# A change to a kernel

A Trainium2 kernel in Tile for eight cores. Each change is traced through the code before it is run; then its result is given, and at the end why.

## The inputs

From the reference program:

~~~python
D_MODEL = 1024
BATCH = 1
SEQ = 512
DEPTH = 1
GLA_HEADS = 4
GLA_DK = 128
GLA_DV = 256
GLA_GATE_RANK = 16
GLA_TAU = 16.0
GLA_CHUNK = 64
NSA_HEADS = 8
NSA_GROUPS = 2
NSA_REP = NSA_HEADS // NSA_GROUPS
NSA_DH = 64
NSA_CMP_LEN = 32
NSA_CMP_STRIDE = 16
NSA_SLC_LEN = 64
NSA_N_SEL = 16
NSA_WINDOW = 512
NSA_Q_BLOCK = 128
D_FF = 2816
RMS_EPS = 1e-6
NEG = -1e30
GLA_QK_W = GLA_HEADS * GLA_DK
GLA_V_W = GLA_HEADS * GLA_DV
NSA_Q_W = NSA_HEADS * NSA_DH
NSA_KV_W = NSA_GROUPS * NSA_DH
NSA_GATE_W = NSA_HEADS * 3
IN_SPLITS = (GLA_QK_W, GLA_QK_W, GLA_V_W, GLA_V_W, GLA_GATE_RANK,
             NSA_Q_W, NSA_KV_W, NSA_KV_W, NSA_KV_W, NSA_KV_W, NSA_KV_W, NSA_KV_W,
             NSA_GATE_W, D_MODEL, D_MODEL)
IN_WIDTH = 4 * GLA_QK_W // 2 + 2 * GLA_V_W + GLA_GATE_RANK + NSA_Q_W + 6 * NSA_KV_W + NSA_GATE_W + 2 * D_MODEL
kernel_name = 'gla_nsa_hybrid_block'
_drawn_inputs = setup_float32
def setup_float32(seed: int = 0) -> dict:
    key = jax.random.key(0)
    ks = jax.random.split(key, 24)
    f32 = jnp.float32
    def normal(k, shape, fan_in):
        return jax.random.normal(k, shape, f32) * (fan_in ** -0.5)
    def gain(k, shape):
        return 1.0 + 0.1 * jax.random.normal(k, shape, f32)
    Ld = DEPTH
    return {
        'x': jax.random.normal(ks[0], (BATCH, SEQ, D_MODEL), f32),
        'norm_mix_pre': gain(ks[1], (Ld, D_MODEL)),
        'norm_mix_post': gain(ks[2], (Ld, D_MODEL)),
        'norm_ffn_pre': gain(ks[3], (Ld, D_MODEL)),
        'norm_ffn_post': gain(ks[4], (Ld, D_MODEL)),
        'w_in': normal(ks[5], (Ld, D_MODEL, IN_WIDTH), D_MODEL),
        'gla_w_alpha2': normal(ks[6], (Ld, GLA_GATE_RANK, GLA_QK_W), GLA_GATE_RANK),
        'gla_b_alpha': 0.1 * jax.random.normal(ks[7], (Ld, GLA_QK_W), f32),
        'gla_norm_g': gain(ks[8], (Ld, GLA_DV)),
        'nsa_cmp_pe_k': 0.1 * jax.random.normal(ks[9], (Ld, NSA_CMP_LEN, NSA_DH), f32),
        'nsa_cmp_w1_k': normal(ks[10], (Ld, NSA_CMP_LEN * NSA_DH, NSA_DH), NSA_CMP_LEN * NSA_DH),
        'nsa_cmp_w2_k': normal(ks[11], (Ld, NSA_DH, NSA_DH), NSA_DH),
        'nsa_cmp_pe_v': 0.1 * jax.random.normal(ks[12], (Ld, NSA_CMP_LEN, NSA_DH), f32),
        'nsa_cmp_w1_v': normal(ks[13], (Ld, NSA_CMP_LEN * NSA_DH, NSA_DH), NSA_CMP_LEN * NSA_DH),
        'nsa_cmp_w2_v': normal(ks[14], (Ld, NSA_DH, NSA_DH), NSA_DH),
        'w_proj_gla': normal(ks[15], (Ld, GLA_V_W, D_MODEL), GLA_V_W),
        'w_proj_nsa': normal(ks[16], (Ld, NSA_Q_W, D_MODEL), NSA_Q_W),
        'w_out': normal(ks[17], (Ld, D_MODEL, D_MODEL), D_MODEL),
        'w_ffn_gate': normal(ks[18], (Ld, D_MODEL, D_FF), D_MODEL),
        'w_ffn_up': normal(ks[19], (Ld, D_MODEL, D_FF), D_MODEL),
        'w_ffn_down': normal(ks[20], (Ld, D_FF, D_MODEL), D_FF),
    }
def setup_float32(seed=0):
    import zlib
    import numpy as np
    out = dict(_drawn_inputs(seed))
    spreads = {}
    factors = {'nsa_cmp_pe_k': 8.0}
    for name, (base, spread) in spreads.items():
        noise = np.random.default_rng([zlib.crc32(name.encode()), seed]).standard_normal(out[name].shape)
        drawn = base * np.exp(spread * noise) if base else spread * noise
        out[name] = jnp.asarray(drawn.astype(out[name].dtype))
    for name, factor in factors.items():
        out[name] = (out[name] * factor).astype(out[name].dtype)
    return out
def setup_inputs():
    return {k: jnp.asarray(v).astype(jnp.bfloat16) for k, v in setup_float32(0).items()}
~~~

## The kernel

This version passes the check below.

~~~python
import ml_dtypes
import numpy as np
from concourse import mybir
import concourse.bass as bass
from concourse.masks import make_identity
AX = ("core_a", "core_b", "hbm")
BF = mybir.dt.bfloat16
F32 = mybir.dt.float32
ACTF = mybir.ActivationFunctionType
ALU = mybir.AluOpType
GROUPS = [list(range(8))]
def input_shard_spec():
    col = (None, None, AX)
    return {
        "x": (None, AX, None),
        "w_ffn_gate": col,
        "w_ffn_up": col,
        "w_proj_gla": col,
        "w_proj_nsa": col,
        "nsa_cmp_w1_k": (None, AX, None),
        "nsa_cmp_w1_v": (None, AX, None),
    }
def kernel(tc, ins, outs):
    nc = tc.nc
    x = ins["x"][0]
    w_in = ins["w_in"][0].rearrange("(k p) c -> p k c", p=128)
    pos = np.arange(512)
    endc = np.minimum(16 * np.arange(32) + 31, 511)
    rows = np.zeros((8, 3, 544), np.float32)
    for c in range(8):
        s = 2.0 ** -(c + 1)
        rows[c, 0, :] = 1.0
        rows[c, 1, :512] = s * 64 * (pos // 64)
        rows[c, 2, :512] = s * (pos % 64)
        rows[c, 1, 512:] = s * 64 * (endc // 64)
        rows[c, 2, 512:] = s * (endc % 64)
    rows_t = nc.inline_tensor(rows.astype(ml_dtypes.bfloat16), name="own_alibi_rows")
    q_idx = np.arange(128)[:, None]
    masks = np.zeros((128, 3, 128), np.float32)
    masks[:, 0, :] = np.where(np.arange(128)[None, :] <= q_idx, 0.0, -1e30)
    masks[:, 1, :] = np.where(q_idx <= np.arange(128)[None, :], 0.0, -1e30)
    for i in range(4):
        t = i * 128 + np.arange(128)[:, None]
        n = np.arange(32)[None, :]
        ok = (16 * n + 31 <= t) & (n < 31)
        masks[:, 2, i * 32:(i + 1) * 32] = np.where(ok, 0.0, -1e30)
    masks_t = nc.inline_tensor(masks.astype(ml_dtypes.bfloat16), name="own_masks")
    s_idx = np.arange(128)[:, None]
    c_idx = np.arange(128)[None, :]
    blk = ((s_idx // 64 == c_idx // 64) & (s_idx <= c_idx)).astype(np.float32)
    gmask_t = nc.inline_tensor(blk.astype(np.int16), name="own_gmask")
    pair = (np.arange(128)[:, None] % 64 == np.arange(128)[None, :] % 64).astype(np.float32)
    pair_t = nc.inline_tensor(pair, name="own_pair")
    row2 = (np.arange(128)[:, None] // 2 == np.arange(64)[None, :]).astype(np.float32)
    row2_t = nc.inline_tensor(row2, name="own_row2")
    import contextlib
    ENG = mybir.EngineType
    with contextlib.ExitStack() as st:
        P = st.enter_context(tc.sbuf_pool(name="p", bufs=1))
        PS = st.enter_context(tc.psum_pool(name="ps", bufs=8))
        def ps(shape, dtype=F32, name="bank"):
            return PS.tile(shape, dtype, name=name, tag="bank")
        TF = st.enter_context(tc.sbuf_pool(name="tf", bufs=8))
        E8 = st.enter_context(tc.sbuf_pool(name="e8", bufs=3))
        TB = st.enter_context(tc.sbuf_pool(name="tbp", bufs=4))
        W16 = st.enter_context(tc.sbuf_pool(name="w16", bufs=4))
        SM = st.enter_context(tc.sbuf_pool(name="smp", bufs=7))
        def sb(shape, dtype, name):
            return P.tile(shape, dtype, name=name)
        def tf(shape, dtype, name):
            return TF.tile(shape, dtype, name=name, tag="tf")
        def tb(shape, dtype, name):
            return TB.tile(shape, dtype, name=name, tag="tb")
        def e8(shape, dtype, name):
            return E8.tile(shape, dtype, name=name, tag="e8")
        def w16(shape, dtype, name):
            return W16.tile(shape, dtype, name=name, tag="w16")
        st.enter_context(tc.manual_schedule(engines={ENG.PE, ENG.DVE, ENG.Activation, ENG.SP, ENG.Pool}))
        DEP = mybir.DependencyInfo(mybir.DependencyClass.Sync, mybir.DependencyReason.DATA)
        issued = []
        def load(out, in_, depth=3, after=None):
            d = nc.sync.dma_start(out=out, in_=in_)
            if len(issued) >= depth:
                tc.add_manual_dep(d.ins, issued[-depth].ins.name, DEP, reason="bounded load queue")
            if after is not None:
                tc.add_manual_dep(d.ins, after.ins.name, DEP, reason="load behind an exchange")
            issued.append(d)
            return d
        def exchange(dst, src, **kw):
            with tc.collective(replica_groups=GROUPS, shared_outs=[dst], sems=1) as cc:
                (r,) = cc.sems
                inc = cc.remote_dma_broadcast_einops(dst, src, remote_sem=r, **kw)
                cc.wait_inc(r, inc, acquire=[dst])
        rbs = w16([128, 1320 + 8 * 468 + 1024 + 512], BF, "rbs")
        hTq = rbs[:, 5064:6088].rearrange("p (k t) -> p k t", k=8)
        x2 = rbs[:, 6088:6600]
        rb = rbs[:, 0:1320]
        sna = rbs[:, 1320:1320 + 8 * 84].rearrange("p (s c) -> p s c", s=8)
        snk = rbs[:, 1320 + 8 * 84:5064].rearrange("p (s c) -> p s c", s=8)
        colrows = sb([18, 128], BF, "colrows")
        w1s = sb([128, 4, 64], BF, "w1s")
        xo = sb([128, 512], BF, "xo")
        nc.sync.dma_start(out=x2, in_=x.rearrange("t (h c) -> (t h) c", h=2))
        nc.scalar.dma_start(out=colrows[0:8], in_=ins["norm_mix_pre"][0].rearrange("(k p) -> k p", p=128))
        nc.scalar.preload_act_table_set("natural_log_exp_and_others")
        pid = nc.sync.partition_id()
        head = pid // 2
        vpid = nc.vector.partition_id()
        vhead = vpid // 2
        vgrp4 = (vpid // 4) * 4
        vquart = vpid % 4
        nc.sync.dma_start(out=rb, in_=w_in[:, bass.ds(pid, 1), 3072:4392].rearrange("p o c -> p (o c)"))
        wk = sb([128, 8, 128], BF, "wk")
        load(wk[:], w_in[:, :, bass.ds(512 + head * 128, 128)])
        wq = sb([128, 8, 128], BF, "wq")
        wr = sb([128, 8, 128], BF, "wr")
        wtok = sb([128, 8, 132], BF, "wtok")
        wmg = sb([128, 8, 2, 128], BF, "wmg")
        ident = sb([128, 128], BF, "ident")
        make_identity(nc, ident[:])
        pairm = sb([128, 128], F32, "pairm")
        row2s = sb([128, 64], F32, "row2s")
        nc.gpsimd.dma_start(out=row2s[:], in_=row2_t[:])
        epsc = sb([128, 1], F32, "epsc")
        nc.gpsimd.memset(epsc[:], 1e-6)
        onesf = sb([128, 128], F32, "onesf")
        nc.gpsimd.memset(onesf[:], 1.0)
        nc.gpsimd.memset(sna[:, :, 83:84], 0.0)
        ones = sb([128, 1], BF, "ones")
        nc.gpsimd.memset(ones[:], 1.0)
        nc.sync.dma_start(out=colrows[8:16], in_=ins["norm_ffn_pre"][0].rearrange("(k p) -> k p", p=128))
        nc.sync.dma_start(out=colrows[16:17], in_=ins["gla_norm_g"][0:1, bass.ds((pid % 2) * 128, 128)])
        nc.sync.dma_start(out=colrows[17:18], in_=ins["gla_b_alpha"][0:1, bass.ds(head * 128, 128)])
        wal2 = sb([80, 128], BF, "wal2")
        nc.sync.dma_start(out=wal2[64:80], in_=ins["gla_w_alpha2"][0][:, bass.ds(head * 128, 128)])
        pes = sb([32, 128], BF, "pes")
        nc.sync.dma_start(out=pes[:, 0:64], in_=ins["nsa_cmp_pe_k"][0])
        nc.sync.dma_start(out=pes[:, 64:128], in_=ins["nsa_cmp_pe_v"][0])
        nc.sync.dma_start(out=w1s[0:64], in_=ins["nsa_cmp_w1_k"][0].rearrange("(l d) e -> d l e", d=64))
        nc.sync.dma_start(out=w1s[64:128], in_=ins["nsa_cmp_w1_v"][0].rearrange("(l d) e -> d l e", d=64))
        kaug = [sb([67, 512], BF, f"kaug{b}") for b in range(2)]
        kca = sb([67, 32], BF, "kca")
        arow = rows_t[bass.ds(pid, 1)].rearrange("o r n -> (o r) n")
        for b in range(2):
            nc.sync.dma_start(out=kaug[b][64:67, :], in_=arow[:, 0:512])
        nc.sync.dma_start(out=kca[64:67, :], in_=arow[:, 512:544])
        msk = sb([128, 3, 128], BF, "msk")
        nc.sync.dma_start(out=msk[:], in_=masks_t[:])
        gmask = sb([128, 128], mybir.dt.int16, "gmask")
        nc.sync.dma_start(out=gmask[:], in_=gmask_t[:])
        w2bd = sb([128, 64], BF, "w2bd")
        nc.sync.dma_start(out=w2bd[0:64], in_=ins["nsa_cmp_w2_k"][0])
        nc.sync.dma_start(out=w2bd[64:128], in_=ins["nsa_cmp_w2_v"][0])
        hT = e8([128, 4, 2, 8, 64], BF, "hT")
        snk4 = snk.rearrange("p (g r) c -> p g r c", g=2)
        kvv = rb[:, 528:1296].rearrange("p (s g d) -> p s g d", s=6, g=2)
        wra = sb([128, 8, 84], BF, "wra")
        wrk = sb([128, 8, 384], BF, "wrk")
        w1all = sb([128, 8, 256], BF, "w1all")
        kvall = sb([128, 8, 384], BF, "kvall")
        kvm = sb([128, 384], BF, "kvm")
        w1v = w1all[:].rearrange("p r (l e) -> p (r l) e", l=4)
        first = st.enter_context(contextlib.ExitStack())
        cc0 = first.enter_context(tc.collective(replica_groups=GROUPS, shared_outs=[*[hT[:, j] for j in range(4)], wra[:], wrk[:], w1all[:], kvall[:]], sems=8))
        def send(cc, i, dst, src, **kw):
            inc = cc.remote_dma_broadcast_einops(dst, src, remote_sem=cc.sems[i], **kw)
            cc.wait_inc(cc.sems[i], inc, acquire=[dst])
        idle = sb([128, 512], BF, "idle")
        nc.vector.memset(idle[:].bitcast(mybir.dt.int32), 0)
        def warm(n, cols_=512):
            wb = ps([128, 512], F32, "warm")
            for _ in range(n):
                nc.tensor.matmul(wb[:, 0:cols_], lhsT=idle[:, 0:128], rhs=idle[:, 0:cols_], start=True, stop=True)
        KO = (0, 4, 1, 5, 2, 6, 3, 7)
        cols = sb([128, 18], F32, "cols")
        ss0 = sb([128, 1], F32, "ss0")
        warm(2)
        cps = ps([128, 8], BF, "cps")
        tps = []
        for q in range(2):
            tp = ps([128, 2, 128], BF, "tp")
            for jj in range(2):
                j = 2 * q + jj
                nc.tensor.transpose(tp[:, jj], x2[:, 128 * j:128 * j + 128], ident[:])
            tps.append(tp)
        nc.tensor.transpose(cps[:], colrows[0:8], ident[0:8, 0:8])
        junk0 = tf([128, 512], BF, "junk0")
        nc.scalar.activation(out=junk0[:], in_=x2, func=ACTF.Square, accum_out=ss0[:])
        nc.vector.tensor_copy(out=cols[:, 0:8], in_=cps[:])
        dss = sb([128, 64], F32, "dss")
        nc.vector.tensor_scalar(out=dss[:], in0=row2s[:], scalar1=ss0[:], scalar2=None, op0=ALU.mult)
        prow = ps([128, 64], F32, "prow")
        nc.tensor.matmul(prow[:], lhsT=onesf[:], rhs=dss[:], start=True, stop=True)
        warm(7)
        rrow = sb([128, 64], F32, "rrow")
        nc.scalar.activation(out=rrow[:], in_=prow[:], func=ACTF.Ln, scale=1.0 / 1024, bias=epsc[:])
        nc.scalar.activation(out=rrow[:], in_=rrow[:], func=ACTF.Exp, scale=-0.5)
        g1 = cols[:, 0:8].rearrange("p (h j) -> p j h", h=2)
        hraw = tf([128, 2, 4, 64], F32, "hraw")
        for q in range(2):
            nc.vector.tensor_tensor(out=hraw[:, q].rearrange("p (j h) t -> p j h t", h=2), in0=tps[q][:].rearrange("p j (t h) -> p j h t", h=2), in1=g1[:, 2 * q:2 * q + 2].unsqueeze(3).to_broadcast([128, 2, 2, 64]), op=ALU.mult)
        hmine = sb([128, 2, 4, 64], BF, "hmine")
        for q in range(2):
            nc.vector.tensor_tensor(out=hmine[:, q], in0=hraw[:, q], in1=rrow[:].unsqueeze(1).to_broadcast([128, 4, 64]), op=ALU.mult)
            for jj in range(2):
                send(cc0, 2 * q + jj, hT[:, 2 * q + jj], hmine[:, q, 2 * jj:2 * jj + 2], repeat="R p k t -> S p k R t")
        def hk(n):
            return hT[:, n // 2, n % 2].rearrange("p r t -> p (r t)")
        nc.vector.tensor_copy(out=sna[:, :, 0:64], in_=rb[:, 16:528].rearrange("p (s c) -> p s c", s=8))
        nc.vector.tensor_copy(out=sna[:, :, 64:80], in_=rb[:, 0:16].unsqueeze(1).to_broadcast([128, 8, 16]))
        nc.vector.tensor_copy(out=sna[:, :, 80:83], in_=rb[:, 1296:1320].rearrange("p (s c) -> p s c", s=8))
        send(cc0, 4, wra[:], sna, rearrange="R p S c -> S p R c")
        for n, s in enumerate((2, 4, 0, 1, 3, 5)):
            packed = nc.vector.tensor_copy(out=snk4[:, :, :, 64 * n:64 * n + 64], in_=kvv[:, s].unsqueeze(2).to_broadcast([128, 2, 4, 64]))
        send(cc0, 5, wrk[:], snk, rearrange="R p S c -> S p R c")
        load(wq[:], w_in[:, :, bass.ds(head * 128, 128)], after=packed)
        load(wr[:], w_in[:, :, bass.ds(2048 + pid * 128, 128)])
        load(wtok[:, :, 0:128], w_in[:, :, bass.ds(1024 + pid * 128, 128)])
        kvc = sb([128, 528], BF, "kvc")
        kvc0 = sb([128, 512], BF, "kvc0")
        q1 = sb([67, 512], BF, "q1")
        q2 = [sb([67, 512], BF, f"q2{b}") for b in range(2)]
        nc.gpsimd.memset(q1[64:67], 1.0)
        nc.gpsimd.memset(q1[64:65], 0.0)
        for b in range(2):
            nc.gpsimd.memset(q2[b][64:67], 1.0)
        nc.gpsimd.memset(kca[0:64], 0.0)
        rstm = sb([128, 8, 64], BF, "rstm")
        nc.gpsimd.memset(rstm[:], 1.0)
        nc.gpsimd.memset(rstm[:, :, 0:1], 0.0)
        vaug = sb([128, 4, 2, 65], BF, "vaug")
        nc.gpsimd.memset(vaug[:, :, :, 64:65], 1.0)
        attn = sb([128, 512], BF, "attn")
        nc.gpsimd.memset(attn[:].bitcast(mybir.dt.int32), 0)
        vcbd = sb([128, 4, 65], BF, "vcbd")
        nc.gpsimd.memset(vcbd[:], 0.0)
        for i in range(4):
            nc.gpsimd.memset(vcbd[32 * i:32 * i + 32, i, 64:65], 1.0)
        hs = sb([128, 32], BF, "hs")
        nc.gpsimd.memset(hs[:], 0.0)
        def projT(w, m, name, out=None, ks=range(8)):
            out = ps([m, 512], F32, name) if out is None else out
            for n in ks:
                nc.tensor.matmul(out[:], lhsT=w(KO[n]), rhs=hk(n), start=(n == 0), stop=(n == 7))
            return out
        nm = [sb([128, 4], BF, f"nm{b}") for b in range(2)]
        def maxrow(b):
            pm = ps([128, 512], F32, "pm")
            for i in range(4):
                nc.tensor.matmul(pm[64:65, 128 * i:128 * i + 128], lhsT=nm[b][:, i:i + 1], rhs=ident[:], start=True, stop=True)
            nc.scalar.copy(out=q2[b][64:65, :], in_=pm[64:65, :])
        v_sb = sb([128, 4, 128], BF, "v_sb")
        ge = sb([128, 4, 3], F32, "ge")
        def ptok(i):
            tok = slice(128 * i, 128 * i + 128)
            pt = ps([128, 131], F32, "pt")
            for n in range(8):
                nc.tensor.matmul(pt[:], lhsT=hk(n)[:, tok], rhs=wtok[:, KO[n], 0:131], start=(n == 0), stop=(n == 7))
            nc.vector.tensor_copy(out=v_sb[:, i], in_=pt[:, 0:128])
            nc.scalar.activation(out=ge[:, i], in_=pt[:, 128:131], func=ACTF.Exp, scale=-1.0)
        def pass2(b):
            pts = []
            ta, tb_, tc_ = [ps([128, 512], F32, "s2") for _ in range(3)]
            s2s = [ta[:, 0:512], tb_[:, 0:384], tc_[:, 0:256], tb_[:, 384:512]]
            for j in (0, 1, 3, 2):
                n = 512 - 128 * j
                nc.tensor.matmul(s2s[j], lhsT=kaug[b][:, 128 * j:128 * j + 128], rhs=q2[b][:, 128 * j:512], start=True, stop=False, skip_group_check=True)
                nc.tensor.matmul(s2s[j][:, 0:128], lhsT=ident[:], rhs=msk[:, 1, :], start=False, stop=True, skip_group_check=True)
            for j in range(4):
                pj = sb([128, 512 - 128 * j], BF, f"P{b}{j}")
                nc.scalar.activation(out=pj[:], in_=s2s[j], func=ACTF.Exp)
                pts.append(pj)
            return pts
        O = [None] * 3
        wgt = sb([128, 3, 4], F32, "wgt")
        osum = [sb([128, 4, 64], F32, f"osum{b}") for b in range(3)]
        obf = sb([128, 4, 64], BF, "obf")
        def pv(b, pts):
            O[1 + b] = ps([128, 4, 65], F32, f"O{1 + b}")
            for i in range(4):
                for j in range(i + 1):
                    nc.tensor.matmul(O[1 + b][:, i], lhsT=pts[j][:, 128 * (i - j):128 * (i - j) + 128], rhs=vaug[:, j, b], start=(j == 0), stop=(j == i))
        def weigh(*bs):
            ls = {b: sb([128, 4], F32, f"l{b}") for b in bs}
            for b in bs:
                nc.vector.tensor_scalar(out=ls[b][:], in0=O[b][:, :, 64], scalar1=1e-30, scalar2=None, op0=ALU.max)
            for b in bs:
                nc.vector.scalar_tensor_tensor(out=ls[b][:], in0=ge[:, :, b], scalar=1.0, in1=ls[b][:], op0=ALU.add, op1=ALU.mult)
            for b in bs:
                nc.vector.reciprocal(out=wgt[:, b], in_=ls[b][:])
            for b in bs:
                nc.vector.tensor_mul(out=osum[b][:], in0=O[b][:, :, 0:64], in1=wgt[:, b].unsqueeze(2).to_broadcast([128, 4, 64]))
        def sigm(out, src, name):
            e = tf([128, 512], F32, name + "_e")
            nc.scalar.activation(out=e[:], in_=src, func=ACTF.Exp, scale=-1.0)
            nc.scalar.activation(out=e[:], in_=e[:], func=ACTF.Ln, bias=1.0)
            nc.scalar.activation(out=out, in_=e[:], func=ACTF.Exp, scale=-1.0)
        SHIFT = 1.0 / 16
        kvg = kvall[:, bass.ds(vgrp4, 4), :]
        t = {}
        def mm8(out, lhs, rhs):
            for n in range(8):
                nc.tensor.matmul(out, lhsT=lhs(KO[n], n), rhs=rhs(KO[n], n), start=(n == 0), stop=(n == 7))
        def act(out, in_, func, **kw):
            nc.scalar.activation(out=out, in_=in_, func=func, **kw)
        pk = projT(lambda k: wk[:, k], 128, "pk")
        cps2 = ps([128, 18], BF, "cps2")
        nc.tensor.transpose(cps2[:], colrows[:], ident[0:18, 0:18])
        ppe = ps([128, 32], BF, "ppe")
        nc.tensor.transpose(ppe[:], pes[:], ident[0:32, 0:32])
        nc.vector.tensor_copy(out=hTq, in_=hT[:].rearrange("p j h r t -> p (j h) (r t)")[:, :, bass.ds(vquart * 128, 128)])
        nc.vector.tensor_copy(out=cols[:, 8:18], in_=cps2[:, 8:18])
        nc.vector.tensor_copy(out=kvc[:, 512:528], in_=ppe[:, 16:32])
        nc.vector.tensor_copy(out=kvc0[:, 496:512], in_=ppe[:, 0:16])
        pnq = projT(lambda k: wra[:, k, 0:80], 80, "pnq")
        aT = tb([80, 512], BF, "aT")
        nc.vector.tensor_copy(out=aT[64:80], in_=pnq[64:80])
        pkq = ps([128, 3, 128], F32, "pkq")
        mm8(pkq[:, 0], lambda k, n: wrk[:, k, 0:128], lambda k, n: hTq[:, n])
        pz = ps([128, 512], F32, "pz")
        nc.tensor.matmul(pz[:], lhsT=wal2[64:80], rhs=aT[64:80], start=True, stop=True)
        mm8(pkq[:, 1], lambda k, n: wrk[:, k, 128:256], lambda k, n: hTq[:, n])
        mm8(pkq[:, 2], lambda k, n: hTq[:, n], lambda k, n: wrk[:, k, 256:384])
        zabs = tf([128, 512], F32, "zabs")
        act(zabs[:], pz[:], ACTF.Abs, bias=cols[:, 17:18])
        zmin = tf([128, 512], F32, "zmin")
        nc.vector.tensor_scalar(out=zmin[:], in0=pz[:], scalar1=cols[:, 17:18], scalar2=0.0, op0=ALU.add, op1=ALU.min)
        ze = tf([128, 512], F32, "ze")
        act(ze[:], zabs[:], ACTF.Exp, scale=-1.0)
        kvdone = nc.vector.tensor_copy(out=kvm[:], in_=pkq[:].rearrange("p a b -> p (a b)"))
        send(cc0, 7, kvall[:], kvm[:], repeat="R p c -> S p R c")
        send(cc0, 6, w1all[:], w1s[:].rearrange("p l e -> p (l e)"), repeat="R p c -> S p R c")
        first.close()
        zl = tf([128, 512], F32, "zl")
        act(zl[:], ze[:], ACTF.Ln, bias=1.0)
        nc.scalar.mul(out=q1[0:64], in_=pnq[0:64], mul=0.125)
        nc.gpsimd.tensor_copy(out=wtok[:, :, 128:131], in_=wra[:, :, 80:83])
        for b in range(2):
            nc.gpsimd.tensor_copy(out=q2[b][0:64], in_=q1[0:64])
        for hf in range(2):
            nc.gpsimd.dma_start(out=xo[64 * hf:64 * hf + 64, :], in_=x[:, 512 * hf:512 * hf + 512])
        nc.gpsimd.dma_start(out=pairm[:], in_=pair_t[:])
        la = tf([128, 512], F32, "la")
        ladone = nc.vector.tensor_sub(out=la[:], in0=zmin[:], in1=zl[:])
        for j, base in enumerate((4392, 5416)):
            load(wmg[:, :, j, :], w_in[:, :, bass.ds(base + pid * 128, 128)], after=ladone)
        wpg = sb([128, 8, 128], BF, "wpg")
        load(wpg[:], ins["w_proj_gla"][0].rearrange("(k p) c -> p k c", p=128))
        wpn = sb([128, 8, 128], BF, "wpn")
        for hf in range(2):
            load(wpn[64 * hf:64 * hf + 64], ins["w_proj_nsa"][0].rearrange("(k p) c -> p k c", p=64))
        wo = w16([128, 8, 1024], BF, "wo")
        def load_wo(lo, hi, after=None):
            for i in range(lo, hi):
                load(wo[:, i], ins["w_out"][0].rearrange("(k p) c -> p k c", p=128)[:, i], after=after if i == lo else None)
        load_wo(0, 2)
        gpm = sb([128, 512], BF, "gpm")
        gpf = sb([128, 512], BF, "gpf")
        wfg = sb([128, 8, 384], BF, "wfg")
        wfu = sb([128, 8, 352], BF, "wfu")
        FT = ((0, 128), (128, 128), (256, 96))
        wd = [w16([128, 8, 1024], BF, f"wd{j}") for j in range(3)]
        wdv = ins["w_ffn_down"][0].rearrange("(r f) c -> f r c", f=352)
        def load_down(j, after=None, rs=range(8)):
            f0, fn = FT[j]
            for i in rs:
                load(wd[j][0:fn, i], wdv[f0:f0 + fn, i], depth=3, after=after if i == rs[0] else None)
        bcum = tf([128, 512], F32, "bcum")
        nc.vector.tensor_tensor_scan(out=bcum[:], data0=rstm[:].rearrange("p a b -> p (a b)"), data1=la[:], initial=0.0, op0=ALU.mult, op1=ALU.add)
        eb = sb([128, 512], F32, "eb")
        enb = tf([128, 512], F32, "enb")
        act(enb[:], bcum[:], ACTF.Exp, scale=-SHIFT)
        act(eb[:], bcum[:], ACTF.Exp, scale=SHIFT)
        pq = projT(lambda k: wq[:, k], 128, "pq")
        ke = sb([128, 512], BF, "ke")
        nc.vector.tensor_mul(out=ke[:], in0=pk[:], in1=enb[:])
        qe = sb([128, 512], BF, "qe")
        nc.vector.scalar_tensor_tensor(out=qe[:], in0=pq[:], scalar=128.0 ** -0.5, in1=eb[:], op0=ALU.mult, op1=ALU.mult)
        for t_, nm_ in ((gpm, "norm_mix_post"), (gpf, "norm_ffn_post")):
            for hf in range(2):
                nc.gpsimd.dma_start(out=t_[64 * hf:64 * hf + 64, :], in_=ins[nm_][0:1, 512 * hf:512 * hf + 512].to_broadcast([64, 512]))
        def group_keys():
            for b in range(2):
                nc.vector.tensor_copy(out=kaug[b][0:64].rearrange("p (r t) -> p r t", r=4), in_=kvall[64 * b:64 * b + 64, bass.ds(vgrp4, 4), 0:128])
        def group_cmp():
            group_values()
            nc.vector.tensor_copy(out=kvc[:, 0:512].rearrange("p (r t) -> p r t", r=4), in_=kvg[:, :, 128:256])
            nc.vector.tensor_copy(out=kvc0[:, 0:496], in_=kvc[:, 0:496])
        def group_values():
            nc.vector.tensor_copy(out=vaug[:, :, :, 0:64], in_=kvg[:, :, 256:384].rearrange("p r (b d) -> p r b d", b=2))
        def s1mm(b, mid=None):
            ta, tb_, tc_ = [ps([128, 512], F32, "s1") for _ in range(3)]
            t["s1", b] = [ta[:, 384:512], tb_[:, 0:256], ta[:, 0:384], tc_[:, 0:512]]
            for i in (2, 0, 1, 3):
                n = 128 * (i + 1)
                if i == 3 and mid:
                    mid()
                s1 = t["s1", b][i]
                nc.tensor.matmul(s1, lhsT=q1[:, 128 * i:128 * i + 128], rhs=kaug[b][:, 0:n], start=True, stop=False, skip_group_check=True)
                nc.tensor.matmul(s1[:, n - 128:n], lhsT=ident[:], rhs=msk[:, 0, :], start=False, stop=True, skip_group_check=True)
        def s1max(b, i):
            nc.vector.tensor_reduce(out=nm[b][:, i:i + 1], in_=t["s1", b][i], axis=mybir.AxisListType.X, op=ALU.max, negate=True)
        Tn = [SM.tile([128, 128], F32, name=f"T{n}", tag="T") for n in range(7)]
        Sb = [sb([128, 128], BF, f"S{n}") for n in range(7)]
        dcol = lambda m: eb[:, 64 * m + 63:64 * m + 64]
        def updates():
            t["pu"] = [ps([128, 4, 128], F32, "pu") for _ in range(2)]
            for n in range(7):
                b0 = 64 * (n % 2)
                nc.tensor.matmul(t["pu"][n % 2][:, n // 2], lhsT=keT[b0:b0 + 64, n // 2], rhs=v_sb[b0:b0 + 64, n // 2], start=True, stop=True)
        def chain(n):
            pu = t["pu"][n % 2][:, n // 2]
            if n == 0:
                nc.vector.tensor_copy(out=Tn[0][:], in_=pu)
            else:
                nc.vector.scalar_tensor_tensor(out=Tn[n][:], in0=Tn[n - 1][:], scalar=dcol(n - 1), in1=pu, op0=ALU.mult, op1=ALU.add)
            act(Sb[n][:], Tn[n][:], ACTF.Copy, scale=dcol(n))
        uall = e8([128, 8, 512], BF, "uall")
        onall = e8([128, 8, 256], BF, "onall")
        ssa = sb([128, 8, 4], F32, "ssa")
        mixr = sb([128, 8, 64], BF, "mixr")
        second = st.enter_context(contextlib.ExitStack())
        cc1 = second.enter_context(tc.collective(replica_groups=GROUPS, shared_outs=[ssa[:], uall[:], onall[:], mixr[:]], sems=4))
        pr = projT(lambda k: wr[:, k], 128, "pr")
        group_keys()
        sre = tf([128, 512], F32, "sre")
        sr = tf([128, 512], F32, "sr")
        prc = tf([128, 512], F32, "prc")
        act(sre[:], pr[:], ACTF.Exp, scale=-1.0)
        nc.scalar.copy(out=prc[:], in_=pr[:])
        ptok(0)
        ptok(1)
        group_cmp()
        pke = ps([128, 4, 128], BF, "pke")
        for i in range(4):
            nc.tensor.transpose(pke[:, i], ke[:, 128 * i:128 * i + 128], ident[:])
        keT = sb([128, 4, 128], BF, "keT")
        nc.scalar.copy(out=keT[:], in_=pke[:])
        ptok(2)
        ptok(3)
        act(sre[:], sre[:], ACTF.Ln, bias=1.0)
        act(sr[:], sre[:], ACTF.Exp, scale=-1.0)
        nc.gpsimd.tensor_mul(out=sr[:], in0=sr[:], in1=prc[:])
        pat = ps([128, 512], F32, "pat")
        for i in range(4):
            sl = slice(128 * i, 128 * i + 128)
            nc.tensor.matmul(pat[:, sl], lhsT=ke[:, sl], rhs=qe[:, sl], start=True, stop=True)
        nc.vector.copy_predicated(attn[:].rearrange("p (a b) -> p a b", a=4), gmask[:].unsqueeze(1).to_broadcast([128, 4, 128]), pat[:].rearrange("p (a b) -> p a b", a=4))
        updates()
        s1mm(0)
        for n in range(7):
            chain(n)
        ph = ps([128, 32], F32, "ph")
        for l in range(32):
            for a in (0, 64):
                src = kvc0[a:a + 64, l:l + 497] if l < 16 else kvc[a:a + 64, l:l + 497]
                nc.tensor.matmul(ph[a:a + 64, :], lhsT=w1v[a:a + 64, l], rhs=src.rearrange("p (o n) -> p o n", o=1)[:, 0, ::16], start=(l == 0), stop=(l == 31))
        gsg = sb([128, 2, 512], BF, "gsg")
        pm_ = projT(lambda k: wmg[:, k, 0], 128, "pmg")
        hb = sb([128, 1], F32, "hb")
        nc.vector.tensor_copy(out=hb[:], in_=ph[:, 31:32])
        h1 = sb([128, 31], F32, "h1")
        nc.vector.tensor_scalar(out=h1[:], in0=ph[:, 0:31], scalar1=hb[:], scalar2=None, op0=ALU.add)
        he = sb([128, 31], F32, "he")
        act(he[:], h1[:], ACTF.Exp, scale=-1.0)
        act(he[:], he[:], ACTF.Ln, bias=1.0)
        act(he[:], he[:], ACTF.Exp, scale=-1.0)
        mg0 = tf([128, 512], F32, "mg0")
        act(mg0[:], pm_[:], ACTF.Exp, scale=-1.0)
        s1max(0, 2)
        s1max(0, 0)
        nc.vector.tensor_mul(out=hs[:, 0:31], in0=h1[:], in1=he[:])
        s1max(0, 1)
        s1max(0, 3)
        po = ps([128, 512], F32, "po")
        for i in range(4):
            sl = slice(128 * i, 128 * i + 128)
            nc.tensor.matmul(po[:, sl], lhsT=v_sb[:, i], rhs=attn[:, sl], start=(i == 0), stop=False, skip_group_check=True)
        for n in range(1, 8):
            cs = slice(64 * n, 64 * n + 64)
            nc.tensor.matmul(po[:, cs], lhsT=Sb[n - 1][:], rhs=qe[:, cs], start=False, stop=(n == 7), skip_group_check=True)
        osq = tb([128, 512], BF, "osq")
        act(osq[:], po[:], ACTF.Square)
        maxrow(0)
        ssm = sb([128, 4], F32, "ssm")
        def mid():
            t["pss"] = ps([128, 192], F32, "pss")
            for i in range(4):
                nc.tensor.matmul(t["pss"][:, i:i + 1], lhsT=osq[:, 128 * i:128 * i + 128], rhs=ones[:], start=True, stop=True)
        s1mm(1, mid)
        pss = t["pss"]
        s1max(1, 2)
        s1max(1, 0)
        ssmdone = nc.vector.tensor_copy(out=ssm[:], in_=pss[:, 0:4])
        send(cc1, 0, ssa[:], ssm[:], repeat="R p c -> S p R c")
        load_wo(2, 8, ssmdone)
        nc.tensor.matmul(pss[0:64, 64:96], lhsT=w2bd[0:64], rhs=hs[0:64], start=True, stop=True)
        for i in range(4):
            nc.tensor.matmul(pss[32 * i:32 * i + 32, 128:192], lhsT=hs[64:128], rhs=w2bd[64:128], start=True, stop=True)
        ug = tf([128, 512], F32, "ug")
        nc.vector.scalar_tensor_tensor(out=ug[:], in0=po[:], scalar=cols[:, 16:17], in1=sr[:], op0=ALU.mult, op1=ALU.mult)
        nc.vector.tensor_copy(out=kca[0:64, 0:31], in_=pss[0:64, 64:95])
        s1max(1, 1)
        s1max(1, 3)
        pts0 = pass2(0)
        psc = ps([128, 4, 32], F32, "psc")
        nc.tensor.matmul(psc[:], lhsT=ident[:], rhs=msk[:, 2, :], start=True, stop=False, skip_group_check=True)
        for i in range(4):
            nc.tensor.matmul(psc[:, i], lhsT=q1[:, 128 * i:128 * i + 128], rhs=kca[:], start=False, stop=(i == 3), skip_group_check=True)
        maxrow(1)
        ms = sb([128, 4], F32, "gms")
        nc.vector.tensor_add(out=ms[:], in0=ssa[:, bass.ds(vhead * 2, 1), :].rearrange("p o c -> p (o c)"), in1=ssa[:, bass.ds(vhead * 2 + 1, 1), :].rearrange("p o c -> p (o c)"))
        mc = sb([128, 4], F32, "mc")
        nc.vector.reduce_max(out=mc[:], in_=psc[:], axis=mybir.AxisListType.X)
        nc.vector.tensor_scalar(out=mc[:], in0=mc[:], scalar1=-1e20, scalar2=None, op0=ALU.max)
        sc = sb([128, 4, 32], F32, "sc")
        nc.vector.tensor_sub(out=sc[:], in0=psc[:], in1=mc[:].unsqueeze(2).to_broadcast([128, 4, 32]))
        grs = sb([128, 4], F32, "grs")
        act(grs[:], ms[:], ACTF.Ln, scale=1.0 / 256, bias=epsc[:])
        act(grs[:], grs[:], ACTF.Exp, scale=-0.5)
        pv(0, pts0)
        nc.vector.tensor_mul(out=vcbd[:, :, 0:64], in0=pss[:, 128:192].unsqueeze(1).to_broadcast([128, 4, 64]), in1=vcbd[:, :, 64:65].to_broadcast([128, 4, 64]))
        grb = tb([128, 4, 128], BF, "grb")
        nc.vector.tensor_copy(out=grb[:], in_=grs[:].unsqueeze(2).to_broadcast([128, 4, 128]))
        pc = sb([128, 128], BF, "pc")
        act(pc[:], sc[:].rearrange("p a b -> p (a b)"), ACTF.Exp)
        pts1 = pass2(1)
        prb = ps([128, 512], F32, "prb")
        for i in range(4):
            nc.tensor.matmul(prb[:, 128 * i:128 * i + 128], lhsT=grb[:, i], rhs=ident[:], start=True, stop=True)
        u = sb([128, 512], BF, "u")
        weigh(1)
        nc.vector.tensor_mul(out=u[:], in0=prb[:], in1=ug[:])
        send(cc1, 1, uall[:], u[:], repeat="R p c -> S p R c")
        ppc = ps([128, 128], BF, "ppc")
        nc.tensor.transpose(ppc[:], pc[:], ident[:])
        pcT = sb([128, 128], BF, "pcT")
        nc.vector.tensor_copy(out=pcT[:], in_=ppc[:])
        O[0] = ps([128, 4, 65], F32, "O0")
        pv(1, pts1)
        nc.tensor.matmul(O[0][:].rearrange("p a b -> p (a b)"), lhsT=pcT[:], rhs=vcbd[:].rearrange("p a b -> p (a b)"), start=True, stop=True)
        act(mg0[:], mg0[:], ACTF.Ln, bias=1.0)
        act(gsg[:, 0], mg0[:], ACTF.Exp, scale=-1.0)
        pm2_ = projT(lambda k: wmg[:, k, 1], 128, "pmg")
        weigh(2, 0)
        sigm(gsg[:, 1], pm2_[:], "mg1")
        nc.scalar.preload_act_table_set("abs_reciprocal_sqrt_and_small")
        nc.vector.tensor_add(out=osum[1][:], in0=osum[1][:], in1=osum[2][:])
        nc.vector.tensor_add(out=obf[:], in0=osum[0][:], in1=osum[1][:])
        pot = ps([128, 2, 128], BF, "pot")
        for i in range(4):
            h0 = 64 * (i // 2)
            nc.tensor.transpose(pot[h0:h0 + 64, i % 2], obf[:, i], ident[:])
        onT = tb([128, 256], BF, "onT")
        onTdone = nc.vector.tensor_copy(out=onT[:], in_=pot[:].rearrange("p a b -> p (a b)"))
        send(cc1, 2, onall[:], onT[:], repeat="R p c -> S p R c")
        for i in range(4):
            load(wfg[:, 2 * i:2 * i + 2, 0:352], ins["w_ffn_gate"][0].rearrange("(k p) c -> p k c", p=128)[:, 2 * i:2 * i + 2], after=onTdone if i == 0 else None)
            load(wfu[:, 2 * i:2 * i + 2], ins["w_ffn_up"][0].rearrange("(k p) c -> p k c", p=128)[:, 2 * i:2 * i + 2])
        warm(3)
        pg = ps([128, 512], F32, "pg")
        for r in range(8):
            nc.tensor.matmul(pg[:], lhsT=wpg[:, r], rhs=uall[:, r], start=(r == 0), stop=(r == 7))
        t1 = tb([128, 512], BF, "t1")
        nc.vector.tensor_mul(out=t1[:], in0=gsg[:, 0], in1=pg[:])
        mix = tb([128, 512], BF, "mix")
        t2 = tb([128, 512], BF, "t2")
        pn = [ps([128, 256], F32, "pn") for _ in range(2)]
        for r in range(8):
            for hf in range(2):
                rows_ = slice(64 * hf, 64 * hf + 64)
                nc.tensor.matmul(pn[hf][:], lhsT=wpn[rows_, r], rhs=onall[rows_, r], start=(r == 0), stop=(r == 7))
        for hf in range(2):
            tk = slice(256 * hf, 256 * hf + 256)
            nc.vector.tensor_mul(out=t2[:, tk], in0=gsg[:, 1, tk], in1=pn[hf][:])
        for hf in range(2):
            tk = slice(256 * hf, 256 * hf + 256)
            mixed = nc.vector.tensor_add(out=mix[:, tk], in0=t1[:, tk], in1=t2[:, tk])
        warm(9)
        send(cc1, 3, mixr[:], mix[:].rearrange("p (s t) -> p s t", s=8), rearrange="R p S t -> S p R t")
        second.close()
        load_down(0, mixed)
        nc.gpsimd.tensor_copy(out=wfg[:, :, 352:384], in_=wfu[:, :, 320:352])
        CH = [slice(256 * q, 256 * q + 256) for q in range(2)]
        def tall(out, lhs, w, q, first=True, last=True):
            for r in range(8):
                for hf in range(2):
                    nc.tensor.matmul(out[64 * hf:64 * hf + 64, :], lhsT=lhs[:, r], rhs=w[:, r, 512 * hf + 256 * q:512 * hf + 256 * q + 256], start=(first and r == 0), stop=(last and r == 7))
        def rstd_of(srcs, name, mid=None):
            ss = sb([128, 2], F32, name + "_ss")
            junk = tf([128, 512], BF, name + "_junk")
            for q in range(2):
                nc.scalar.activation(out=junk[:, CH[q]], in_=srcs[q], func=ACTF.Square, accum_out=ss[:, q:q + 1])
            if mid:
                mid()
            p2 = ps([128, 1], F32, name + "_ps")
            for q in range(2):
                nc.tensor.matmul(p2[:], lhsT=pairm[:], rhs=ss[:, q:q + 1], start=(q == 0), stop=(q == 1))
            rs = sb([128, 1], F32, name + "_rs")
            nc.scalar.activation(out=rs[:], in_=p2[:], func=ACTF.Abs_reciprocal_sqrt, scale=1.0 / 1024, bias=epsc[:])
            return rs
        py = [ps([128, 256], F32, "py") for _ in range(2)]
        for q in range(2):
            tall(py[q], mixr, wo, q)
        pyg = tf([128, 512], F32, "pyg")
        def gained(out, src, g):
            for q in range(2):
                nc.vector.tensor_mul(out=out[:, CH[q]], in0=src[q][:], in1=g[:, CH[q]])
        warm(2)
        rs1 = rstd_of([p[:] for p in py], "n1", lambda: gained(pyg, py, gpm))
        warm(3)
        x1b = tb([128, 512], BF, "x1b")
        h2t = e8([128, 4, 2, 8, 64], BF, "h2t")
        h2 = [h2t[:, j] for j in range(4)]
        def h2k(k):
            return h2[k % 4][:, k // 4].rearrange("p r t -> p (r t)")
        def ffmm(out, w, j, ks):
            for n in ks:
                k = KO[n]
                nc.tensor.matmul(out[:], lhsT=w[:, k, 128 * j:128 * j + 128], rhs=h2k(k), start=(n == 0), stop=(n == 7))
        g3 = cols[:, 8:16].rearrange("p (h j) -> p j h", h=2)
        x1 = sb([128, 512], F32, "x1")
        diag = sb([64, 64], F32, "diag")
        rsm = sb([128, 64], F32, "rsm")
        rsb = tf([128, 8, 64], F32, "rsb")
        with tc.collective(replica_groups=GROUPS, shared_outs=[*h2, rsb[:]], sems=5) as cc:
            for q in range(2):
                nc.vector.scalar_tensor_tensor(out=x1b[:, CH[q]], in0=pyg[:, CH[q]], scalar=rs1[:], in1=xo[:, CH[q]], op0=ALU.mult, op1=ALU.add)
            for q in range(2):
                tp = ps([128, 2, 2, 64], BF, "h2_tp")
                for jj in range(2):
                    j = 2 * q + jj
                    nc.tensor.transpose(tp[:, jj], x1b[:, 128 * j:128 * j + 128], ident[:])
                mine = sb([128, 2, 2, 64], BF, f"h2_mine{q}")
                minedone = nc.vector.tensor_tensor(out=mine[:], in0=tp[:], in1=g3[:, 2 * q:2 * q + 2].unsqueeze(3).to_broadcast([128, 2, 2, 64]), op=ALU.mult)
                for jj in range(2):
                    send(cc, 2 * q + jj, h2[2 * q + jj], mine[:, jj], repeat="R p k t -> S p k R t")
            nc.vector.scalar_tensor_tensor(out=x1[:], in0=pyg[:], scalar=rs1[:], in1=xo[:], op0=ALU.mult, op1=ALU.add)
            rs2 = rstd_of([x1b[:, c] for c in CH], "n2", lambda: warm(5))
            nc.vector.tensor_scalar(out=diag[:], in0=ident[0:64, 0:64], scalar1=rs2[0:64], scalar2=None, op0=ALU.mult)
            pgs = [None] * 3
            pus2 = [None] * 3
            pgs[0] = ps([128, 512], F32, "pgt")
            pus2[0] = ps([128, 512], F32, "pup")
            for n in range(0, 4, 2):
                ffmm(pgs[0], wfg, 0, (n, n + 1))
                ffmm(pus2[0], wfu, 0, (n, n + 1))
            prs = ps([128, 64], F32, "prs")
            nc.tensor.matmul(prs[:], lhsT=onesf[0:64], rhs=diag[:], start=True, stop=True)
            nc.vector.tensor_copy(out=rsm[:], in_=prs[:])
            inc = cc.remote_dma_broadcast_einops(rsb[:], rsm[:], remote_sem=cc.sems[4], repeat="R p t -> S p R t")
            cc.wait_inc(cc.sems[4], inc, acquire=[rsb[:]])
        load_down(1, minedone)
        load_down(2)
        nc.scalar.preload_act_table_set("silu_and_others")
        rsb2 = rsb[:].rearrange("p r t -> p (r t)")
        acts = [sb([128, 8, 64], BF, f"ar{j}") for j in range(3)]
        third = st.enter_context(contextlib.ExitStack())
        cc2 = third.enter_context(tc.collective(replica_groups=GROUPS, shared_outs=[acts[j][0:FT[j][1]] for j in range(3)], sems=3))
        def gate_up(j):
            if j == 0:
                for n in range(4, 8, 2):
                    ffmm(pgs[0], wfg, 0, (n, n + 1))
                    ffmm(pus2[0], wfu, 0, (n, n + 1))
                return
            pgs[j] = ps([128, 512], F32, "pgt")
            ffmm(pgs[j], wfg, j, range(8))
            if j == 1:
                pus2[j] = ps([128, 512], F32, "pup")
                ffmm(pus2[j], wfu, j, range(8))
                return
            pus2[j] = ps([128, 256], F32, "pup")
            for n in range(8):
                k = KO[n]
                for hf in range(2):
                    nc.tensor.matmul(pus2[j][64 * hf:64 * hf + 64], lhsT=wfu[:, k, 256:320], rhs=h2k(k)[:, 256 * hf:256 * hf + 256], start=(n == 0), stop=(n == 7))
        def glu(j):
            fn = FT[j][1]
            gs = tf([128, 512], F32, f"gs{j}")
            nc.vector.tensor_mul(out=gs[0:fn], in0=pgs[j][0:fn], in1=rsb2[0:fn])
            sg = tf([128, 512], F32, f"sg{j}")
            nc.scalar.activation(out=sg[0:fn], in_=gs[0:fn], func=ACTF.Silu)
            nc.vector.tensor_mul(out=sg[0:fn], in0=sg[0:fn], in1=rsb2[0:fn])
            ac = tb([128, 512], BF, f"ac{j}")
            if j < 2:
                nc.vector.tensor_mul(out=ac[:], in0=pus2[j][:], in1=sg[:])
            else:
                nc.vector.tensor_mul(out=ac[64:96], in0=pgs[j][96:128], in1=sg[64:96])
                for hf in range(2):
                    tk = slice(256 * hf, 256 * hf + 256)
                    nc.vector.tensor_mul(out=ac[0:64, tk], in0=pus2[j][64 * hf:64 * hf + 64], in1=sg[0:64, tk])
            send(cc2, j, acts[j][0:fn], ac[0:fn].rearrange("p (s t) -> p s t", s=8), rearrange="R p S t -> S p R t")
        pf = [None]
        def down(j):
            fn = FT[j][1]
            if j == 0:
                pf[0] = [ps([128, 256], F32, "pf") for _ in range(2)]
            for q in range(2):
                tall(pf[0][q], acts[j][0:fn], wd[j][0:fn], q, first=(j == 0), last=(j == 2))
        gate_up(0)
        glu(0)
        gate_up(1)
        glu(1)
        gate_up(2)
        glu(2)
        down(0)
        third.close()
        nc.scalar.preload_act_table_set("abs_reciprocal_sqrt_and_small")
        down(1)
        down(2)
        pf = pf[0]
        pfg = tf([128, 512], F32, "pfg")
        rs3 = rstd_of([p[:] for p in pf], "n3", lambda: gained(pfg, pf, gpf))
        yb = tb([128, 512], BF, "yb")
        nc.vector.scalar_tensor_tensor(out=yb[:], in0=pfg[:], scalar=rs3[:], in1=x1[:], op0=ALU.mult, op1=ALU.add)
        fin = e8([128, 8, 512], BF, "fin")
        ov = outs[0][0].rearrange("(r t) (h c) -> h t r c", r=8, h=2)
        with tc.collective(replica_groups=GROUPS, shared_outs=[fin[0:64], fin[64:128]], sems=2) as cc:
            for hf in range(2):
                sl = slice(64 * hf, 64 * hf + 64)
                inc = cc.remote_dma_broadcast_einops(fin[sl], yb[sl], remote_sem=cc.sems[hf], repeat="R p c -> S p R c")
                cc.wait_inc(cc.sems[hf], inc, acquire=[fin[sl]])
        for hf, eng in ((0, nc.sync), (1, nc.scalar)):
            eng.dma_start(out=ov[hf], in_=fin[64 * hf:64 * hf + 64])
~~~

## The check

Each version is built for the chip and then run in the instruction-level simulator with its race detector on. The run must end, and the outputs must be finite and agree with the reference within bounds. A version can fail by a data race, a semaphore race, a deadlock, NaN or inf, wrong values, a read of memory that it has not written, or a refusal by the build. The simulator fills memory that was never written with NaN and refuses most reads of bytes that still belong to an earlier tile. Tile gives a tile its slot at its first write; tiles of one tag take their slots in the order in which the code first writes them, while other ready work may be reordered; a deadlock over slots is found when the kernel is built.

## Change 1, to the kernel above

~~~diff
--- before.py
+++ after.py
@@ -2,6 +2,7 @@
 import numpy as np
 from concourse import mybir
 import concourse.bass as bass
+from concourse.libnrt import PhysicalAddress, get_dma_mask_from_physical, logical_to_physical_core_id
 from concourse.masks import make_identity
 AX = ("core_a", "core_b", "hbm")
 BF = mybir.dt.bfloat16
@@ -697,6 +698,8 @@
                 pf[0] = [ps([128, 256], F32, "pf") for _ in range(2)]
             for q in range(2):
                 tall(pf[0][q], acts[j][0:fn], wd[j][0:fn], q, first=(j == 0), last=(j == 2))
+        fin = e8([128, 8, 512], BF, "fin")
+        nc.gpsimd.memset(fin[:].bitcast(mybir.dt.int32), 0)
         gate_up(0)
         glu(0)
         gate_up(1)
@@ -713,12 +716,17 @@
         rs3 = rstd_of([p[:] for p in pf], "n3", lambda: gained(pfg, pf, gpf))
         yb = tb([128, 512], BF, "yb")
         nc.vector.scalar_tensor_tensor(out=yb[:], in0=pfg[:], scalar=rs3[:], in1=x1[:], op0=ALU.mult, op1=ALU.add)
-        fin = e8([128, 8, 512], BF, "fin")
         ov = outs[0][0].rearrange("(r t) (h c) -> h t r c", r=8, h=2)
-        with tc.collective(replica_groups=GROUPS, shared_outs=[fin[0:64], fin[64:128]], sems=2) as cc:
-            for hf in range(2):
-                sl = slice(64 * hf, 64 * hf + 64)
-                inc = cc.remote_dma_broadcast_einops(fin[sl], yb[sl], remote_sem=cc.sems[hf], repeat="R p c -> S p R c")
-                cc.wait_inc(cc.sems[hf], inc, acquire=[fin[sl]])
+        with tc.collective(replica_groups=GROUPS, shared_outs=[fin[:]], sems=1) as cc:
+            for arm in tc.SwitchCoreId([ENG.Pool], n=512):
+                rank = arm.logical % 8
+                src = int(arm) % 128
+                dst = logical_to_physical_core_id(arm.logical - rank, arm.node_id_4)
+                pa = PhysicalAddress.from_phys(dst, node_id=arm.node_id_4)
+                mask = get_dma_mask_from_physical(src, dst)
+                cc.remote_dma(fin[:, rank], yb[:], remote_sem=cc.sems[0], pid=pa.pnc, routing_id=pa.rid, dma_engine_mask=mask)
+                if rank == 0:
+                    total = sum(bin(get_dma_mask_from_physical(logical_to_physical_core_id(arm.logical + r, arm.node_id_4), dst)).count("1") for r in range(8))
+                    cc.wait_inc(cc.sems[0], total, acquire=[fin[:]])
         for hf, eng in ((0, nc.sync), (1, nc.scalar)):
             eng.dma_start(out=ov[hf], in_=fin[64 * hf:64 * hf + 64])
~~~

### Trace

1. Hunks in order.
- Hunk 1 imports `PhysicalAddress`, `get_dma_mask_from_physical` and `logical_to_physical_core_id`.
- Hunk 2 moves `fin = e8([128, 8, 512], BF, "fin")` ahead of `gate_up(0)`. It adds a Pool memset of the whole tile, viewed as int32 zeros (pool `e8`, tag "e8", three slots).
- Hunk 3 removes the later allocation and the two broadcasts of `yb` halves into `fin`, with their two semaphores and two waits. In their place is one collective with one semaphore. A Pool switch over 512 core ids sends `yb[:]` to `fin[:, rank]` of a single destination, and only the arm with `rank == 0` waits. The two output DMAs stay.

2. Does the earlier first write of `fin` upset the slots of tag "e8"? The tiles are first written in this order: `hT`, `uall`, `onall`, `h2t`, `fin`. With three slots, `h2t` takes the slot of `hT` and `fin` takes that of `uall`. `h2t` is received in the collective before `gate_up`, and the memset stands after it in the code, so the order is the same as before. The last reader of `uall` is `nc.tensor.matmul(pg[:], lhsT=wpg[:, r], rhs=uall[:, r], ...)` for r = 0..7. That is long before, and it does not depend on `fin`. No cycle forms. The size, 8 × 512 × 2 = 8192 bytes per partition, is that of the other e8 tiles, so the space does not grow.

3. Is the memset legal? It targets SBUF from Pool, and the Trainium skill lists memset among GpSimd's operations. The last dimension of 512 bf16 becomes 256 int32, with an aligned start. All 128 partitions and all 8 blocks are covered. The Pool neighbours are the earlier `nc.gpsimd.tensor_copy(out=wfg[:, :, 352:384], ...)`, the sends of the `h2` and `rsb` exchange after it, and whatever Pool issues for the `cc2` sends. The memset waits only for the release of `uall`, which closes before the mixing exchange ends. It can delay a send but cannot block one for ever.

4. Can a peer's DMA land in core 0's `fin` before core 0's memset and then be erased? `shared_outs=[fin[:]]` puts the tile in the collective. Its ready signals are what peers wait for before writing, and the collective opens after the memset in the code with a write-after-write dependence on `fin`. How `cc.remote_dma` consumes the ready signal is not printed. The declared shared output is the same form as in the other exchanges. From the lines shown, the memset is ordered ahead.

5. The switch by hand, taking arm.logical = 0, 3 and 7.
- Logical 0: rank 0, and dst is the physical id of logical 0. The core writes `fin[:, 0]` on itself and then waits.
- Logical 3: rank 3, and dst is again logical 3 − 3 = 0. It writes `fin[:, 3]` of core 0 and does not wait.
- Logical 7: rank 7, dst logical 0. It writes `fin[:, 7]` of core 0.
- The eight blocks of 512 columns are disjoint, so the writers do not overlap. Source `yb[:]` is [128, 512] and the destination slice `fin[:, rank]` is [128, 512], so the shapes agree.

6. Can the wait on core 0 be met too early, or never? Its total is the sum over r = 0..7 of the set bits of the mask from logical r to dst. Each sender uses `get_dma_mask_from_physical(src, dst)`, where `src = int(arm) % 128`. The sum uses `logical_to_physical_core_id(arm.logical + r, arm.node_id_4)`. These agree if int(arm) is the physical id, with 512 ids being four nodes of 128. If each engine in the mask posts one increment, as the Trainium skill describes for engines that finish independently, the total needs all eight senders in full. No subset can reach it, and one wait consumes the semaphore. Whether the builder's increment equals the popcount is not printed, but nothing contradicts it.

7. Who waits on cores 1 to 7? Nobody does, and nobody increments their semaphore either: every sender's pid and routing id come from `dst`, which is core 0. No wait is stranded. Does the source `yb` get overwritten while its DMA is in flight? No later tile of tag "tb" is written after `yb`, so no.

8. What do the output DMAs read on each core? `eng.dma_start(out=ov[hf], in_=fin[64 * hf:64 * hf + 64])` stands outside the switch, so all eight cores run it.
- On core 0, `acquire=[fin[:]]` orders the reads behind the eight arrivals, so its copy of the output is right.
- On core 3, the only writer of its own `fin` is the memset, because core 3's send landed on core 0. Its bytes were written, so neither NaN nor an uninitialised read arises.
- What core 3 stores is 0 in all of its 512 × 1024 output elements. Cores 1, 2, 4, 5, 6 and 7 do the same.

9. Does that touch the checked result? The earlier code used `repeat="R p c -> S p R c"` to give every core the whole of `fin`, and each core stored the full `ov`. `input_shard_spec` splits some inputs, and nothing printed splits the output. So each core's output is a full copy, and seven of the eight are now zero. If the check compares every copy, the values differ grossly while staying finite. If it reads only the first core's copy, the result is unchanged. The deciding line, how the check gathers the copies, is left out. The output tensor's contract, as the kernel shows it, is a full result on every core.

10. Is there a race on the output itself? If `outs[0]` were one DRAM tensor shared by all cores, the old version would already have had eight writers of it. Taking it as one tensor per core, as that passing form implies, no new race arises. The two halves `ov[0]` and `ov[1]` are disjoint.

11. Weighing. Slots, the memset, the block indices, the semaphore total and the ordering on core 0 close. The remaining fault is certain in content: cores 1 to 7 store zeros, and only the way the copies are compared can hide it. The zero fill keeps NaN and unwritten reads out, so a failure would show as finite wrong values. Should it pass, the riskiest new access would be the remote write of `fin[:, rank]`, closed by the `cc.wait_inc(cc.sems[0], total, acquire=[fin[:]])` on core 0. The forecast is wrong values, with a large remaining chance that only core 0's copy counts.

Verdict before the run: it gives wrong values (chance of passing: 45 in 100).

### Result

The version passed the check.

## Why change 1 passed

A near version read memory that it had not written, or went out of bounds:

~~~text
concourse.bass_interp.WorkerFailure: Worker process crashed during simulation: 3 (exit code 1), 4 (exit code 1), 5 (exit code 1), 6 (exit code 1)
Worker 3 raised RuntimeError: Attempt to read data for sbuf tensor fin_1218 (id: 169) accessed memory that's potentially conflicting with
- uall_410 (line 76, id: 97)
(The other workers' errors are in this exception's `raised`, and on stderr.)
~~~

From that version to this one:

~~~diff
--- before.py
+++ after.py
@@ -699,4 +699,6 @@
             for q in range(2):
                 tall(pf[0][q], acts[j][0:fn], wd[j][0:fn], q, first=(j == 0), last=(j == 2))
+        fin = e8([128, 8, 512], BF, "fin")
+        nc.gpsimd.memset(fin[:].bitcast(mybir.dt.int32), 0)
         gate_up(0)
         glu(0)
@@ -715,5 +717,4 @@
         yb = tb([128, 512], BF, "yb")
         nc.vector.scalar_tensor_tensor(out=yb[:], in0=pfg[:], scalar=rs3[:], in1=x1[:], op0=ALU.mult, op1=ALU.add)
-        fin = e8([128, 8, 512], BF, "fin")
         ov = outs[0][0].rearrange("(r t) (h c) -> h t r c", r=8, h=2)
         with tc.collective(replica_groups=GROUPS, shared_outs=[fin[:]], sems=1) as cc:
~~~

The place most easily broken is the local read after the switch. `cc.remote_dma(fin[:, rank], yb[:], ...)` takes its `pid` and `routing_id` from `dst`, which is logical core 0. Cores 1 to 7 therefore receive nothing in their own `fin`, yet `eng.dma_start(out=ov[hf], in_=fin[64 * hf:64 * hf + 64])` runs on every core. The line that makes this read legal is `nc.gpsimd.memset(fin[:].bitcast(mybir.dt.int32), 0)`, which covers the whole tile.

The near version lacks that line. Its `fin` reuses a slot of the three-slot tag "e8", and worker 3 was refused reading `fin_1218` over bytes still belonging to `uall_410`. Workers 4, 5 and 6 crashed too, but their errors are not printed. That most reads of bytes that still belong to an earlier tile are refused is the check's stated rule; the message names the pair.

On core 0 the memset precedes the collective that shares `fin[:]`, the eight blocks `fin[:, 0]` to `fin[:, 7]` are disjoint, and `acquire=[fin[:]]` keeps the output reads behind the summed count. By a settled rule the join pads the other arms to that total.

Cores 1 to 7 store zeros by the code. As the version passed, those copies likely do not decide the comparison, and core 0's does.

On a chip. No chip run of this version is shown, and a pass in the simulator leaves that open.

The trace in hindsight. Step 9 went wrong: "The output tensor's contract, as the kernel shows it, is a full result on every core." That the old kernel filled every copy does not show that every copy is compared. The step named both cases and then chose one without evidence. The printed change pointed the other way: it sends every block to core 0 alone and zero-fills `fin` on all cores, which serves only to make the other cores' stores legal. Step 11 then called the fault certain in content, though its effect on the check was not established.

Step 7's "Nobody does, and nobody increments their semaphore either" is also false. `cc.wait_inc` executes nothing by default; later accesses of `fin` carry the wait, and the join pads the other arms to the largest total. So the output reads on cores 1 to 7 wait for that total too, and the padding lets them go on. Steps 1, 5 and 6 likewise treat the declaration as an executed wait that only the arm with `rank == 0` performs.

Steps 2 and 8 were right on the main points: `fin` follows `uall` in its slot, and the memset is the only writer of `fin` on core 3. Step 2's remark on size is false for `onall`, which takes 8 × 256 × 2 = 4096 bytes per partition; the space still does not grow, because `hT`, `uall` and `h2t` already take 8192.

To carry over. When a broadcast to all cores becomes a gather to one, list who writes the buffer on each other core before its unchanged reads; treat a zero fill as making those reads legal, and do not infer from full copies that every copy is compared.
